# A change to a kernel

A Trainium2 kernel in raw Bass. Each change is traced through the code before it is run; then its result is given, and at the end why.

## The inputs

From the reference program:

~~~python
D_MODEL = 1024
BATCH = 1
SEQ = 256
DEPTH = 1
DEC_BATCH = 1
DEC_SEQ = 64
PAST_LEN = 128
CHUNK = 64
QBLOCK = 128
GLA_HEADS = 4
GLA_DK = D_MODEL // 8
GLA_DV = D_MODEL // 4
GLA_LOW_RANK = 16
GLA_TAU = 16.0
SB_HEADS = 16
SB_DH = D_MODEL // SB_HEADS
N_GROUPS = 4
EXPERTS_PER_GROUP = 8
N_EXPERTS = N_GROUPS * EXPERTS_PER_GROUP
TOP_K_IN_GROUP = 2
EXPERT_FF = D_MODEL // 2
DEEPNORM_ALPHA = (2.0 * DEPTH) ** 0.25
DEEPNORM_BETA = (8.0 * DEPTH) ** -0.25
LN_EPS = 1e-5
GLA_QK = GLA_HEADS * GLA_DK
GLA_V = GLA_HEADS * GLA_DV
SB_W = SB_HEADS * SB_DH
IN_SPLITS = (GLA_QK, GLA_QK, GLA_V, GLA_V, GLA_LOW_RANK, SB_W, SB_W, SB_W, D_MODEL, D_MODEL)
IN_WIDTH = sum(IN_SPLITS)
IN_OFFSETS = tuple(int(o) for o in np.cumsum(IN_SPLITS)[:-1])
kernel_name = "streaming_gla_stickbreak_hmoe"
~~~

The reference program's inputs, by name, type and shape:

~~~text
x_prompt: float32 [1, 256, 1024]
x_sample: float32 [1, 64, 1024]
cache_sb_k: float32 [1, 1, 128, 16, 64]
cache_sb_v: float32 [1, 1, 128, 16, 64]
state_gla: float32 [1, 1, 4, 128, 256]
c_prompt: float32 [1, 1024]
c_sample: float32 [1, 1024]
w_cond: float32 [1, 1024, 6144]
b_cond: float32 [1, 6144]
w_in: float32 [1, 1024, 8208]
w_gla_a2: float32 [1, 16, 512]
b_gla_a: float32 [1, 512]
gla_norm_g: float32 [1, 4, 256]
w_branch_a: float32 [1, 1024, 1024]
w_branch_b: float32 [1, 1024, 1024]
w_out: float32 [1, 1024, 1024]
ln1_g: float32 [1, 1024]
ln1_b: float32 [1, 1024]
w_group: float32 [1, 1024, 4]
b_group: float32 [1, 4]
w_router: float32 [1, 1024, 32]
b_router: float32 [1, 32]
w_exp_gate: float32 [1, 32, 1024, 512]
w_exp_up: float32 [1, 32, 1024, 512]
w_exp_down: float32 [1, 32, 512, 1024]
ln2_g: float32 [1, 1024]
ln2_b: float32 [1, 1024]
~~~

## The kernel

This version passes the check below. Parts that the changes do not touch are left out, as marked.

~~~python
from contextlib import ExitStack
import concourse.bass as bass
from concourse import mybir
F32 = mybir.dt.float32
BF16 = mybir.dt.bfloat16
I32 = mybir.dt.int32
ALU = mybir.AluOpType
ACT = mybir.ActivationFunctionType
AXX = mybir.AxisListType.X
P = 128
D = 1024
KT = D // P
SEQ, DSEQ, PAST = 256, 64, 128
T = SEQ + DSEQ
TR = (128, 128, 64)
TC = (slice(0, 128), slice(128, 256), slice(256, 320))
GH, DK, DV = 4, 128, 256
SH, SD = 16, 64
# ... lines 19 to 31 left out
ROUNDS = -(-T // SLOTS) - 1
CB = 512
CW = KT * CB
# ... lines 35 to 56 stand in the diff
    ctx = ExitStack()
    with ctx:
        def sb(name, shape, dt=F32, stack=ctx):
            return stack.enter_context(nc.sbuf_tensor(name, shape, dt))
        def sem(name):
            return ctx.enter_context(nc.semaphore(name))
        ident = sb("ident", [P, P])
# ... lines 64 to 74 left out
        tokval = sb("tokval", [P, 3])
        half_base = sb("half_base", [P, 1])
        valid = sb("valid", [P, 3])
# ... lines 78 to 86 stand in the diff
        rstd = sb("rstd", [P, 12])
        wts = sb("wts", [P, 2, 3])
        ring = [sb(f"ring{i}", [P, CW]) for i in range(DENSE_RING)]
        s1 = ExitStack()
        levels = sb("levels", [P, LEVELS, P], F32, s1)
        qa = sb("qa", [P, GH, T], F32, s1)
        ka = sb("ka", [P, GH, T], F32, s1)
        la = sb("la", [P, 3, 512], F32, s1)
        pd = [sb(f"pd{i}", [P, GH, T], F32, s1) for i in range(2)]
        bt = sb("bt", [P, GH, T], F32, s1)
        va = sb("va", [P, 3, D], F32, s1)
# ... lines 98 to 103 stand in the diff
        on = sb("on", [P, 3, D], F32, s1)
        obT = sb("obT", [P, KT, T], F32, s1)
        ckT = sb("ckT", [P, KT, P], F32, s1)
        cv = sb("cv", [P, D], F32, s1)
        qb = sb("qb", [P, KT, T], F32, s1)
        kb = sb("kb", [P, KT, T + 64], F32, s1)
        vb = sb("vb", [P, 3, D], F32, s1)
        ab = [sb(f"ab{i}", [P, 512], F32, s1) for i in range(2)]
        sp_ = [sb(f"sp{i}", [P, 512], F32, s1) for i in range(2)]
        wgt = [sb(f"wgt{i}", [P, 512], F32, s1) for i in range(2)]
        w_lra = sb("w_lra", [P, KT, RANK], F32, s1)
        lraT = ab[1][0:32, 0:T]
        wa2 = sp_[1][0:32, :]
        rows = ab[0][:, 0:P]
        xt = vb
        xn = on
        ck = wgt
        ke = pd[0]
        ket = la
        s1.close()
        s2 = ExitStack()
        ga = sb("ga", [P, KT, T], F32, s2)
        gta = sb("gta", [P, KT, T], F32, s2)
        gtb = sb("gtb", [P, KT, T], F32, s2)
# ... lines 128 to 130 left out
        s2.close()
# ... lines 132 to 136 left out
        s3.close()
        ring += [sb(f"ring{i}", [P, CW]) for i in range(DENSE_RING, RING)]
        x1 = sb("x1", [P, 3, D])
# ... lines 140 to 163 left out
        xrow = sb("xrow", [P, CB])
        xg = sb("xg", [P, 4, 2, SLOTS])
        gs = sb("gs", [P, FF])
        he = sb("he", [P, FT, SLOTS])
        ystage = [sb(f"ystage{i}", [P, CB]) for i in range(2)]
        comb = [ring[6 + t // 2][:, (t % 2) * 2 * D:(t % 2 + 1) * 2 * D] for t in range(3)]
# ... lines 170 to 176 stand in the diff
            norm_ready norm_t h2_ready lg_ps lg_ready ex_in ex_out rank_in rank_ps pos_ready hb_t hb_ready
            flag_ready xr_ps pick_ready plan_ps plan_ready gfr_in gfr_ps gf_ready onehot_ready gather_ps xrow_ready
            xg_t xg_ready gu_ps gs_ready hrow_ready he_t he_ready down_ps ys_ready scattered0 scattered1 comb_in0 comb_in1 comb_in2
            vcol_ready pcol_ready fin_ready stored act_chain dve_chain pool_chain gla_stored rstd_ready nrm_sum
            pe_passed pool_passed""".split()
        S = {n: sem(n) for n in names}
        chunk_in = [sem(f"chunk_in{i}") for i in range(RING)]
        class Chain:
            def __init__(self, eng, s):
                self.eng, self.s, self.n = eng, s, 0
            def add(self, ins):
                self.n += 1
                return ins.then_inc(self.s, 1)
# ... lines 190 to 204 stand in the diff
        def expert_use(s, turn):
            before = len(range(s, ND, DENSE_RING)) if s < DENSE_RING else 0
            return 16 * (before + turn + 1)
        SRC = {"cond": a["w_cond"][0], "in": a["w_in"][0], "ba": a["w_branch_a"][0], "bb": a["w_branch_b"][0],
# ... lines 209 to 211 left out
        def _(sp):
            def expert_chunk(e, q, slot):
                s = chunk_in[slot]
                dst = ring[slot]
                if q < 2:
                    w = (a["w_exp_gate"], a["w_exp_up"])[q][0]
                    src = w[bass.ds(e, 1)].rearrange("e (k p) n -> p (e k) n", p=P)
                    sp.dma_start(dst[:, :].rearrange("p (k n) -> p k n", k=KT), src).then_inc(s, 16)
                else:
                    src = a["w_exp_down"][0][bass.ds(e, 1)].rearrange("e (k p) n -> p (e k) n", p=P)
                    sp.dma_start(dst[:, :].rearrange("p (k n) -> p k n", k=FT), src).then_inc(s, 16)
            for i, (name, c0) in enumerate(DENSE):
                if i >= DENSE_RING:
                    sp.wait_ge(*consumed(i - DENSE_RING))
                src = SRC[name].rearrange("(k p) n -> p k n", p=P)[:, :, c0:c0 + CB]
                sp.dma_start(ring[i % DENSE_RING][:, :].rearrange("p (k n) -> p k n", k=KT), src)\
# ... lines 228 to 258 left out
        def _(pool):
            ch = Chain(pool, S["pool_chain"])
            def select(t, pattern, base, cm, fill, op=ALU.is_ge):
                ch.done()
                ch.add(pool.affine_select(out=t, in_=t, compare_op=op, fill=fill, base=base, pattern=pattern,
                                          channel_multiplier=cm))
            ch.add(pool.memset(ident[:, :], 0.0))
# ... lines 266 to 271 stand in the diff
            for t, v in ((ones[:, :], 1.0), (neg_ones[:, :], -1.0),
                         (neg_tri[:, :], -1.0), (tri_strict[:, :], 1.0), (tri_tau[:, :], 1.0 / TAU),
                         (ident_b[:, :], 0.0), (mask_sb[:, :], 0.0), (valid[:, :], 1.0),
                         (levels[:, :, :], 1.0), (kb[:, :, T:T + 64], 0.0)):
# ... lines 276 to 293 left out
            def iota(dst, width, pattern, base, cm):
                ch.done()
# ... lines 296 to 317 left out
            pool.nop().then_inc(S["const_ready"], 1)
# ... lines 319 to 330 left out
            pool.dma_start(x1[:, 0:2, :], a["x_prompt"][0].rearrange("(t p) d -> p t d", p=P)).then_inc(S["x1_in"], 16)
            pool.dma_start(x1[0:64, 2, :], a["x_sample"][0]).then_inc(S["x1_in"], 16)
            pool.dma_start(w_route[:, :, 0:NG], a["w_group"][0].rearrange("(k p) n -> p k n", p=P)).then_inc(S["x1_in"], 16)
            pool.dma_start(w_route[:, :, NG:NG + E], a["w_router"][0].rearrange("(k p) n -> p k n", p=P)).then_inc(S["x1_in"], 16)
            pool.dma_start(b_route[:, 0:NG], a["b_group"]).then_inc(S["x1_in"], 16)
            pool.dma_start(b_route[:, NG:NG + E], a["b_router"]).then_inc(S["x1_in"], 16)
            for j in range(KT):
                pool.wait_ge(S["taken_dve"], KT + j + 1)
                pool.tensor_tensor(merged[:, j, :], merged[:, j, :], gtb[:, j, :], ALU.add).then_inc(S["merged_ready"], 1)
            pool.dma_start(ln1[:, 0, :], a["ln1_g"][0].partition_broadcast(P)).then_inc(S["vecs_in"], 16)
            pool.dma_start(ln1[:, 1, :], a["ln1_b"][0].partition_broadcast(P)).then_inc(S["vecs_in"], 16)
# ... lines 342 to 366 left out
            for t in range(3):
                n = TR[t]
                pool.dma_start(comb[t][0:n, :], ybuf[4 * P * t:4 * P * t + 4 * n, :].rearrange("(p k) d -> p (k d)", k=4))\
                    .then_inc(S[f"comb_in{t}"], 16)
            pool.dma_start(ln2[:, 0, :], a["ln2_g"][0].partition_broadcast(P)).then_inc(S["vecs_in"], 16)
            pool.dma_start(ln2[:, 1, :], a["ln2_b"][0].partition_broadcast(P)).then_inc(S["vecs_in"], 16)
        @block.scalar
# ... lines 374 to 386 stand in the diff
            act.dma_start(s0[:, :, :], a["state_gla"][0, 0].rearrange("h k v -> k h v")).then_inc(S["misc_in"], 16)
            act.dma_start(cv[:, :], a["cache_sb_v"][0, 0].rearrange("s h d -> s (h d)")).then_inc(S["misc_in"], 16)
# ... lines 389 to 415 stand in the diff
                elif name == "qb":
                    ins = X.activation(qb[:, i, :], src[:, 0:T], ACT.Copy, scale=SD ** -0.5)
                elif name == "ka":
                    ins = X.activation(ka[:, i, :], src[:, 0:T], ACT.Copy)
                elif name == "kb":
                    ins = X.activation(kb[:, i, 0:T], src[:, 0:T], ACT.Copy)
                elif name in ("va", "vb"):
                    dst = va if name == "va" else vb
                    c, t = divmod(i, 3)
                    ins = X.activation(dst[0:TR[t], t, c * CB:c * CB + CB], src[0:TR[t], :], ACT.Copy)
                else:
                    dst = {"ga": ga, "gta": gta, "gtb": gtb}[name]
# ... lines 428 to 433 stand in the diff
                ch.add(X.activation(la[0:n, t, :], bank[3 + t][0:n, :], ACT.Abs))
                ch.done()
                ch.add(X.activation(la[0:n, t, :], la[0:n, t, :], ACT.Exp, scale=-1.0))
                ch.done()
                X.activation(la[0:n, t, :], la[0:n, t, :], ACT.Ln, bias=1.0).then_inc(S["exp_ready"], 1)
            take("lra", 0)
            for i in range(4):
                take("qa", i)
            for t in range(3):
                log_gate(t)
            for i in range(4):
                take("ka", i)
            for i in range(6):
                take("va", i)
            def level_exp(n):
                act.wait_ge(S["dec_ready"], n)
                c = T if n < 7 else SEQ
                X.activation(pd[n % 2][:, :, 0:c], pd[n % 2][:, :, 0:c], ACT.Exp).then_inc(S["exp_ready"], 1)
# ... lines 452 to 457 stand in the diff
                    act.wait_ge(S["lev_ps"], LEVELS + 1)
                    for h in range(GH):
                        X.activation(pd[0][:, h, 0:SEQ], bt[:, h, 0:SEQ], ACT.Exp, scale=-1.0, bias=bt[:, h, SEQ - 1:SEQ])
# ... lines 461 to 467 stand in the diff
                act.wait_ge(S["st_ready"], p + 1)
                act.dma_start(out["gla_state_prompt"][0, 0].rearrange("h k v -> k h v")[:, 2 * p:2 * p + 2, :],
                              sp_[p][:, :].rearrange("p (h v) -> p h v", h=2)).then_inc(S["gla_stored"], 16)
            for p in range(2):
                act.wait_ge(S["st_ready"], p + 3)
                act.dma_start(out["gla_state_sample"][0, 0].rearrange("h k v -> k h v")[:, 2 * p:2 * p + 2, :],
                              ab[p][:, :].rearrange("p (h v) -> p h v", h=2)).then_inc(S["gla_stored"], 16)
            act.wait_ge(S["nrm_sum"], 2)
            rsqrt(0, 12)
            def soft(h):
                b = ab[h % 2]
# ... lines 479 to 481 left out
                ch.add(X.activation(b[:, :], bank[5 + h % 3][:, :], ACT.Abs))
                ch.done()
                ch.add(X.activation(b[:, :], b[:, :], ACT.Exp, scale=-1.0))
                ch.done()
                X.activation(b[:, :], b[:, :], ACT.Ln, bias=1.0).then_inc(S["l_ready"], 1)
            def weights(h):
                act.wait_ge(S["rest_ready"], h + 1)
                X.activation(wgt[h % 2][:, :], bank[5 + h % 3][:, :], ACT.Exp).then_inc(S["w_ready"], 1)
            gates = [(n, i) for n in ("ga", "gta", "gtb") for i in range(8)]
            done = 0
            act.wait_ge(S["go_ps"], 6)
            act.wait_ge(S["gla_stored"], 16 * 6)
            for i in range(SH + 1):
                if i < SH:
                    soft(i)
                if i >= 1:
# ... lines 498 to 503 stand in the diff
                ch.add(X.activation(src[:, :, :], src[:, :, :], ACT.Sigmoid))
            X.activation(ga[:, :, :], ga[:, :, :], ACT.Silu).then_inc(S["sig_ready"], 1)
# ... lines 506 to 508 left out
            for n in range(2):
                act.wait_ge(S["nrm_sum"], 3 + n)
                rsqrt(0, 3)
            act.wait_ge(S["ex_in"], 1)
            X.activation(r4[1][:, :, :], r4[0][:, :, :], ACT.Exp).then_inc(S["ex_out"], 1)
            act.wait_ge(S["ex_in"], 2)
            X.activation(r1[:, 5, :], r1[:, 4, :], ACT.Exp).then_inc(S["ex_out"], 1)
            def rows_of(n):
                act.wait_ge(S["gather_ps"], n + 1)
                X.activation(xrow[:, :], bank[0][:, :], ACT.Copy).then_inc(S["xrow_ready"], 1)
            def silu(n):
                act.wait_ge(S["gu_ps"], n + 1)
                X.activation(gs[SLOTS:P, :], bank[1][0:SLOTS, :], ACT.Silu).then_inc(S["gs_ready"], 1)
            def rows_out(n, b, before):
# ... lines 523 to 525 left out
                X.activation(ystage[b][:, :], bank[3][:, :], ACT.Copy).then_inc(S["ys_ready"], 1)
# ... lines 527 to 549 left out
            act.wait_ge(S["nrm_sum"], 5)
            rsqrt(0, 3)
            for t in range(3):
                act.wait_ge(S["fin_ready"], t + 1)
                dst = out["y_prompt"][0][t * P:t * P + P, :] if t < 2 else out["y_sample"][0]
                act.dma_start(dst, x1[0:TR[t], t, :]).then_inc(S["stored"], 16)
            act.wait_ge(S["stored"], 16 * 5)
        @block.tensor
        def _(pe):
            mm = nc.tensor.matmul
            cur = [0]
            def chunk():
                i = cur[0]
                pe.wait_ge(chunk_in[i % DENSE_RING], dense_use(i))
                cur[0] += 1
                return ring[i % DENSE_RING][:, :].rearrange("p (k n) -> p k n", k=KT)
# ... lines 566 to 591 stand in the diff
                if n >= PROJ_BANKS:
                    who = GROUPS[n - PROJ_BANKS][2]
                    pe.wait_ge(S["taken_act" if who == "act" else "taken_dve"], taken_count(n - PROJ_BANKS, who))
                return bank[n % PROJ_BANKS]
# ... lines 596 to 601 stand in the diff
                    state["w"] = chunk()
                b = free_bank()
                for k in range(KT):
                    last = mm(b[:, 0:T], state["w"][:, k, (i % 4) * P:(i % 4 + 1) * P], rhs[:, k, :],
                              start=(k == 0), stop=(k == KT - 1))
                close(last)
            def tok(i, lhs):
                if i % 3 == 0:
                    state["w"] = chunk()
                b = free_bank()
                t = i % 3
                for k in range(KT):
                    last = mm(b[0:TR[t], :], lhs[:, k, TC[t]], state["w"][:, k, :], start=(k == 0), stop=(k == KT - 1))
                close(last)
            pe.wait_ge(S["h_dve"], KT // 2)
            pe.wait_ge(S["h_act"], KT // 2)
            pe.wait_ge(S["lra_in"], 48)
            b = free_bank()
            for k in range(KT):
                last = mm(b[0:RANK, 0:T], w_lra[:, k, :], hT[:, k, :], start=(k == 0), stop=(k == KT - 1))
# ... lines 622 to 628 stand in the diff
                    .then_inc(S["xla_ps"], 1)
            for i in range(4):
                feat(i, hT)
            for i in range(3):
                tok(i, hT)
            pe.wait_ge(S["la_ready"], 3)
            for h in range(GH):
                b = bank[3 + h]
                hs = slice(h * DK, h * DK + DK)
                mm(b[:, 0:SEQ], la[:, 0, hs], tri_tau[:, :], start=True, stop=False, skip_group_check=True)
                mm(b[:, 128:SEQ], la[:, 1, hs], tri_tau[:, 0:P], start=False, stop=True, skip_group_check=True)
                mm(b[:, SEQ:T], la[0:64, 2, hs], tri_tau[0:64, 0:64], start=False, stop=True, skip_group_check=True)\
                    .then_inc(S["b_ps"], 1)
            for i in range(3, 6):
                tok(i, hT)
            def level(n):
                lhs, rhs = (ka, qa) if n == 0 else (pd[n % 2], pd[n % 2])
                if n:
                    pe.wait_ge(S["pd_ready"], n)
                else:
                    pe.wait_ge(S["b_ready"], 1)
                if n == LEVELS:
                    for h in range(GH):
                        last = mm(bank[6][:, h * P:h * P + P], lhs[:, h, TC[0]], rhs[:, h, TC[1]], start=True, stop=True)
# ... lines 653 to 656 left out
                for h in range(GH):
                    for t in range(2):
                        last = mm(bank[3 + t][:, h * P:h * P + P], lhs[:, h, TC[t]], rhs[:, h, TC[t]], start=True, stop=True)
                    if n < 7:
                        last = mm(bank[5][0:64, h * 64:h * 64 + 64], lhs[:, h, SEQ:T], rhs[:, h, SEQ:T], start=True, stop=True)
                last.then_inc(S["lev_ps"], 1)
            def second(i):
                if i < 16:
# ... lines 665 to 670 stand in the diff
                    level(i // 2)
            pe.wait_ge(S["ke_ready"], 1)
            pe.wait_ge(S["lev_taken"], LEVELS + 1)
            for t in range(3):
                n = TR[t]
                for h in range(GH):
                    last = nc.tensor.transpose(bank[3 + t][0:n, h * P:h * P + P], ke[:, h, TC[t]], ident[:, :])
                last.then_inc(S["ke_t"], 1)
            pe.wait_ge(S["misc_in"], 64)
            for j in range(KT):
                last = nc.tensor.transpose(bank[6 + j // 4][:, (j % 4) * P:(j % 4 + 1) * P],
                                           ck[j // 4][:, (j % 4) * P:(j % 4 + 1) * P], ident[:, :])
# ... lines 683 to 685 left out
            for p in range(2):
                b = bank[6 + p]
                for h in (2 * p, 2 * p + 1):
                    c = slice((h % 2) * DV, (h % 2 + 1) * DV)
                    hv = slice(h * DV, h * DV + DV)
                    for t in range(2):
                        last = mm(b[:, c], ket[:, t, h * DK:h * DK + DK], va[:, t, hv], start=(t == 0), stop=(t == 1))
# ... lines 693 to 734 left out
            def rest(h):
# ... lines 736 to 738 left out
                mm(z[:, 128:256], neg_ones[:, :], s[:, 256:384], start=False, stop=False, skip_group_check=True)
                mm(z[:, 384:448], neg_ones[:, :], s[:, 448:512], start=False, stop=True, skip_group_check=True)\
                    .then_inc(S["rest_ready"], 1)
            def attend(h):
                j, r, w = h // 2, slice(64 * (h % 2), 64 * (h % 2) + 64), wgt[h % 2]
                b, hd = bank[3 + j % 2], slice(h * SD, h * SD + SD)
# ... lines 745 to 747 left out
                elif h % 2 == 0:
                    pe.wait_ge(S["o_taken"], j - 1)
                mm(b[r, 0:256], vb[:, 0, hd], w[:, 0:256], start=True, stop=False, skip_group_check=True)
                mm(b[r, 128:256], vb[:, 1, hd], w[:, 256:384], start=False, stop=True, skip_group_check=True)
                mm(b[r, 256:T], cv[:, hd], w[:, 384:448], start=False, stop=False, skip_group_check=True)
                last = mm(b[r, 256:T], vb[0:64, 2, hd], w[0:64, 448:512], start=False, stop=True, skip_group_check=True)
                if h % 2:
                    last.then_inc(S["o_ready"], 1)
            done = 0
            for i in range(SH + 2):
# ... lines 758 to 760 left out
                    rest(i - 1)
                if i >= 2:
# ... lines 763 to 768 stand in the diff
                b = bank[5 + n % 3]
                if n >= 3:
                    pe.wait_ge(S["kb_tok"], n - 2)
                elif n == 0:
                    pe.wait_ge(S["w_ready"], SH)
                for j in range(4):
# ... lines 775 to 781 stand in the diff
                if j >= 2:
                    pe.wait_ge(S["oa_ready"], j - 1)
                else:
                    pe.wait_ge(S["o_taken"], KT)
                for t in range(3):
                    n = TR[t]
                    last = nc.tensor.transpose(b[:, TC[t]], on[0:n, t, j * P:j * P + P], ident[0:n, 0:n])
# ... lines 789 to 797 left out
            for n in range(6):
                t, c = divmod(n, 2)
                b = bank[5 + n % 3]
                pe.wait_ge(S["taken_dve"], 2 * KT + 4 * c + 4)
                if n >= 3:
                    pe.wait_ge(S["gm_added"], n - 2)
                for j in range(4):
                    last = nc.tensor.transpose(b[0:TR[t], j * P:j * P + P], gmT[:, 4 * c + j, TC[t]], ident[:, :])
                last.then_inc(S["gm_t"], 1)
            for n in range(2 * KT):
                g_, j = divmod(n, KT)
# ... lines 809 to 823 left out
            pe.wait_ge(S["x1_in"], 96)
            for t in range(3):
# ... lines 826 to 828 left out
                mm(lo, ones[0:1, 0:TR[t]], b_route[:, :], start=False, stop=True).then_inc(S["lg_ps"], 1)
# ... lines 830 to 873 left out
            def gate_up(n, s, turn):
# ... lines 875 to 877 left out
                for k in range(KT):
                    for q in range(2):
                        last = mm(bank[1][64 * q:64 * q + 64, :], xg[:, k % 4, k // 4, :],
                                  ring[s + q][:, k * FF:k * FF + FF], start=(k == 0), stop=(k == KT - 1),
                                  skip_group_check=True)
# ... lines 883 to 934 left out
        def _(dve):
            V = nc.vector
            ch = Chain(dve, S["dve_chain"])
            def tile_stats(i0, src, n):
                for c in range(2):
                    ch.add(V.bn_stats(stats[0:n, i0, 6 * c:6 * c + 6], src[:, c * 512:c * 512 + 512]))
                ch.done()
                return V.bn_aggr(mv[0:n, i0, :], stats[0:n, i0, :])
            dve.wait_ge(S["const_ready"], 1)
            dve.wait_ge(S["x_in"], 32)
            for t in range(3):
                last = tile_stats(t, xt[0:TR[t], t, :], TR[t])
            last.then_inc(S["nrm_sum"], 1)
            dve.wait_ge(S["silu_ready"], 1)
            ch.add(V.tensor_copy(cols[:, :], bank[7][:, 0:72]))
            dve.wait_ge(S["rstd_ready"], 1)
            for t in range(3):
                n = TR[t]
                V.tensor_scalar(xn[0:n, t, :], xt[0:n, t, :], mv[0:n, t, 0:1], rstd[0:n, t:t + 1], ALU.subtract,
                                ALU.mult).then_inc(S["xn_ready"], 1)
# ... lines 955 to 967 stand in the diff
                dve.wait_ge(S["xn_t"], k + 1)
                for g_, c in ((0, slice(0, SEQ)), (1, slice(SEQ, T))):
                    last = V.tensor_scalar(hT[:, k, c], bank[3 + k % 2][:, c], mod[:, KT + k, g_:g_ + 1],
                                           mod[:, k, g_:g_ + 1], ALU.mult, ALU.add)
                last.then_inc(S["h_dve"], 1)
            for t in range(3):
                n = TR[t]
                dve.wait_ge(S["exp_ready"], t + 1)
                V.scalar_tensor_tensor(out=la[0:n, t, :], in0=bank[3 + t][0:n, :], scalar=0.0, in1=la[0:n, t, :],
                                       op0=ALU.min, op1=ALU.subtract).then_inc(S["la_ready"], 1)
            dve.wait_ge(S["b_ps"], GH)
            for h in range(GH):
                last = V.tensor_copy(bt[:, h, :], bank[3 + h][:, 0:T])
            last.then_inc(S["b_ready"], 1)
            def halves(t, n):
# ... lines 983 to 986 left out
                v = t[:, :, 0:SEQ].rearrange("p h (b c) -> p h b c", c=size)
# ... lines 988 to 995 left out
            def decayed(n):
                dl, dr, _ = halves(pd[n % 2], n)
                dve.wait_ge(S["exp_ready"], 3 + n)
                V.tensor_tensor(dl, dl, halves(ka, n)[0], ALU.mult)
                V.tensor_tensor(dr, dr, halves(qa, n)[1], ALU.mult).then_inc(S["pd_ready"], 1)
            def masked(n):
# ... lines 1002 to 1008 left out
                for t in range(2):
                    dst = acc[:, t, :, :] if n == 0 else mtmp[:, t, :].rearrange("p (h t) -> p h t", h=GH)
                    last = V.tensor_tensor(dst, bank[3 + t][:, :].rearrange("p (h t) -> p h t", h=GH),
                                           mask.to_broadcast([P, GH, P]), ALU.mult)
                if n < 7:
                    dst = acc[0:64, 2, :, 0:64] if n == 0 else mtmp_s[:, :, :]
                    last = V.tensor_tensor(dst, bank[5][0:64, 0:256].rearrange("p (h t) -> p h t", h=GH),
                                           levels[0:64, n, 0:64].unsqueeze(1).to_broadcast([64, GH, 64]), ALU.mult)
# ... lines 1017 to 1023 stand in the diff
            masked(0)
            for n in range(2, LEVELS + 1):
                decayed(n)
                masked(n - 1)
                if n < LEVELS:
                    log_decay(n + 1)
# ... lines 1030 to 1036 stand in the diff
                dve.wait_ge(S["ke_t"], t + 1)
                V.tensor_copy(ket[0:TR[t], t, :], bank[3 + t][0:TR[t], :]).then_inc(S["ket_ready"], 1)
            dve.wait_ge(S["ck_t"], 1)
            for c in range(2):
                V.tensor_copy(ckT[:, 4 * c:4 * c + 4, :].rearrange("p k s -> p (k s)"), bank[6 + c][:, :]).then_inc(S["ck_ready"], 1)
            for p in range(2):
                dve.wait_ge(S["st_ps"], p + 1)
                V.tensor_copy(sp_[p][:, :], bank[6 + p][:, :]).then_inc(S["st_ready"], 1)
# ... lines 1045 to 1051 stand in the diff
                t, p = divmod(n, 2)
                m = TR[t]
                dve.wait_ge(S["go_ps"], n + 1)
                V.tensor_copy(on[0:m, t, p * 512:p * 512 + 512], bank[5 + n % 3][0:m, :])
                for h in range(2):
                    ins = V.bn_stats(stats[0:m, 4 * t + 2 * p + h, 0:6], bank[5 + n % 3][0:m, h * DV:h * DV + DV])
                ins.then_inc(S["go_ready"], 1)
            dve.wait_ge(S["go_ready"], 6)
            ch.done()
            for i in range(12):
                m = TR[i // 4]
                ch.add(V.bn_aggr(mv[0:m, i, :], stats[0:m, i, 0:6]))
            ch.done()
            ch.add(V.tensor_tensor(mv[:, :, 0], mv[:, :, 0], mv[:, :, 0], ALU.mult))
            ch.done()
            V.tensor_tensor(mv[:, :, 1], mv[:, :, 1], mv[:, :, 0], ALU.add).then_inc(S["nrm_sum"], 1)
            def soft_sum(h):
# ... lines 1069 to 1071 left out
                V.scalar_tensor_tensor(out=sp_[h % 2][:, :], in0=bank[5 + h % 3][:, :], scalar=0.0, in1=ab[h % 2][:, :],
# ... lines 1073 to 1078 left out
            for i in range(SH + 2):
                if i < SH:
                    soft_sum(i)
                if i == 2:
                    dve.wait_ge(S["rstd_ready"], 2)
                    for n in range(12):
                        t, h = divmod(n, GH)
                        m = TR[t]
                        v = on[0:m, t, h * DV:h * DV + DV]
                        last = V.tensor_scalar(v, v, rstd[0:m, n:n + 1], None, ALU.mult)
                    last.then_inc(S["on_ready"], 1)
                if i >= 3 and i % 2 == 1:
                    take_o((i - 3) // 2)
            for n in range(6):
# ... lines 1093 to 1106 stand in the diff
                V.tensor_tensor(merged[:, j, :], bank[n % PROJ_BANKS][:, 0:T], gta[:, j, :], ALU.mult).then_inc(S["taken_dve"], 1)
            for j in range(KT):
                n = g0 + 8 + j
                dve.wait_ge(S["proj_ready"], n + 1)
                V.tensor_tensor(gtb[:, j, :], bank[n % PROJ_BANKS][:, 0:T], gtb[:, j, :], ALU.mult).then_inc(S["taken_dve"], 1)
            dve.wait_ge(S["mod_ready"], 2)
            for j in range(KT):
                n = g0 + 16 + j
                src = bank[n % PROJ_BANKS]
                dve.wait_ge(S["proj_ready"], n + 1)
                if j == 0:
                    dve.wait_ge(S["merged_ready"], KT)
                V.tensor_scalar(gmT[:, j, 0:SEQ], src[:, 0:SEQ], mod[:, 16 + j, 0:1], None, ALU.mult)
                V.tensor_scalar(gmT[:, j, SEQ:T], src[:, SEQ:T], mod[:, 16 + j, 1:2], None, ALU.mult)\
                    .then_inc(S["taken_dve"], 1)
            dve.wait_ge(S["x1_in"], 96)
            for n in range(6):
                t, c = divmod(n, 2)
                m = TR[t]
# ... lines 1126 to 1129 left out
            for n in range(2 * KT):
                g_, j = divmod(n, KT)
# ... lines 1132 to 1136 left out
                V.tensor_scalar(diag[:, :], ident[:, :], mod[:, 40 + j, g_:g_ + 1], None, ALU.mult).then_inc(S["gfr_in"], 1)
# ... lines 1138 to 1141 left out
            def norm_stats():
                for t in range(3):
                    last = tile_stats(t, x1[0:TR[t], t, :], TR[t])
                last.then_inc(S["nrm_sum"], 1)
# ... lines 1146 to 1156 left out
            dve.wait_ge(S["vecs_in"], 32)
            dve.wait_ge(S["rstd_ready"], 3)
# ... lines 1159 to 1162 left out
            dve.wait_ge(S["rstd_ready"], 4)
# ... lines 1164 to 1177 left out
            for t in range(3):
                V.tensor_copy(lg[0:TR[t], t, :], bank[0][0:TR[t], 40 * t:40 * t + NG + E]).then_inc(S["lg_ready"], 1)
            for n in range(6):
                t, c = divmod(n, 2)
                dve.wait_ge(S["hb_t"], n + 1)
                V.tensor_copy(hf[0:TR[t], t, c * 512:c * 512 + 512], bank[5 + n % 3][0:TR[t], :]).then_inc(S["hb_ready"], 1)
# ... lines 1184 to 1236 left out
            def one_hots(n, e, shift):
# ... lines 1238 to 1241 left out
                src = pos[:, :, bass.ds(e, 1)].rearrange("p t e -> p (t e)")
                if shift is None:
                    V.tensor_copy(pcol[:, :], src).then_inc(S["pcol_ready"], 1)
                else:
                    V.tensor_scalar(pcol[:, :], src, shift, None, ALU.subtract).then_inc(S["pcol_ready"], 1)
# ... lines 1247 to 1302 left out
            dve.wait_ge(S["vecs_in"], 64)
            dve.wait_ge(S["rstd_ready"], 5)
            for ins in affine_norm(ln2):
                ins.then_inc(S["fin_ready"], 1)
# ... lines 1307 to 1328 left out
~~~

## The check

Each version is built for the chip and then run in the instruction-level simulator with its race detector on. The run must end, and the outputs must be finite and agree with the reference within bounds. A version can fail by a data race, a semaphore race, a deadlock, NaN or inf, wrong values, a read of memory that it has not written, or a refusal by the build. The simulator fills memory that was never written with NaN and refuses most reads of bytes that still belong to an earlier tile. The race detector takes semaphore waits and drains, with what follows from them, as order. Queue order serves between TensorE's matmuls and transposes, except in the row-tile case below; on another engine it does not order a compute instruction's write after an earlier compute instruction's read, whatever the distance. It also counts as data races, when nothing orders them, two engines on one PSUM bank and 32-partition quadrant, reads included; two matmuls from different row tiles of one tiling mode into one bank and quadrant; and two Pool instructions in which different Q7 cores both read or both write the same 16 partitions, the cores being counted from each operand's start partition. A wait on an engine's compute instruction covers its earlier compute instructions. Most reads of SBUF or PSUM bytes last written under another tensor's name are refused, padding included.

## Change 1, to the kernel above

~~~diff
--- before.py
+++ after.py
@@ -35,22 +35,49 @@
 DENSE_RING = 3
 RING = 9
 LEVELS = 8
-def dense_chunks():
-    order = [("cond", c * CB) for c in range(4)]
-    for name, first, n in (("qa", 0, 1), ("ka", 512, 1), ("va", 1024, 2), ("qb", 3088, 2), ("kb", 4112, 2),
-                           ("vb", 5136, 2), ("ga", 2048, 2), ("gta", 6160, 2), ("gtb", 7184, 2)):
-        order += [("in", first + c * CB) for c in range(n)]
-    order += [("cond", c * CB) for c in range(4, 12)]
-    order += [("ba", 0), ("ba", CB), ("bb", 0), ("bb", CB), ("out", 0), ("out", CB)]
-    return order
-DENSE = dense_chunks()
+def projection_groups():
+    groups, chunks = [], []
+    def chunk(matrix, col):
+        chunks.append((matrix, col))
+        return len(chunks) - 1
+    def cond(c, part):
+        groups.append(("c" + part, c, "act", chunk("cond", c * CB) if part == "r" else len(chunks) - 1))
+    def stretch(items, first_cond, last_cond):
+        c, per = first_cond, 4
+        for i, (name, j, col) in enumerate(items):
+            per = 3 if name == "vb" else 4
+            if j % per == 0:
+                w = chunk("in", col + j // per * CB)
+            groups.append((name, j, "act", w))
+            if c > first_cond and j % per == 0 and groups[-2][0] == "cr":
+                cond(c - 1, "t")
+            if j % per == per - 1 and c < last_cond:
+                cond(c, "r")
+                c += 1
+    for c in range(4):
+        cond(c, "r")
+        cond(c, "t")
+    groups.append(("lra", 0, "act", len(chunks) - 1))
+    for name, first, n, per in (("qa", 0, 4, 4), ("ka", 512, 4, 4), ("va", 1024, 6, 3)):
+        for i in range(n):
+            if i % per == 0:
+                w = chunk("in", first + i // per * CB)
+            groups.append((name, i, "act", w))
+    stretch([("qb", i, 3088) for i in range(8)] + [("kb", i, 4112) for i in range(8)]
+            + [("vb", i, 5136) for i in range(6)], 4, 9)
+    stretch([("ga", i, 2048) for i in range(8)] + [("gta", i, 6160) for i in range(8)]
+            + [("gtb", i, 7184) for i in range(8)], 9, 12)
+    for name in ("ba", "bb", "out"):
+        for i in range(8):
+            if i % 4 == 0:
+                w = chunk(name, i // 4 * CB)
+            groups.append((name, i, "dve", w))
+    return groups, chunks
+GROUPS, DENSE = projection_groups()
 ND = len(DENSE)
-GROUPS = [("lra", 0, "act")]
-for _name, _n in (("qa", 4), ("ka", 4), ("va", 6), ("qb", 8), ("kb", 8), ("vb", 6), ("ga", 8), ("gta", 8), ("gtb", 8)):
-    GROUPS += [(_name, _i, "act") for _i in range(_n)]
-for _name in ("ba", "bb", "out"):
-    GROUPS += [(_name, _i, "dve") for _i in range(8)]
 PROJ_BANKS = 3
+def group_index(name, i):
+    return [g[:2] for g in GROUPS].index((name, i))
 def taken_count(upto, engine):
     return sum(g[2] == engine for g in GROUPS[:upto + 1])
 def build(nc, a, out):
@@ -78,9 +105,9 @@
         q_iota = sb("q_iota", [P, 2])
         x_iota = sb("x_iota", [P, EXTRA])
         cols = sb("cols", [P, 72])
-        silu_c = sb("silu_c", [P, 2, KT])
+        silu_c = sb("silu_c", [P, KT, 32])
         mod = sb("mod", [P, 6 * KT, 2])
-        small = sb("small", [P, 64])
+        total = sb("total", [P, GH])
         eps_col = sb("eps_col", [P, 1])
         stats = sb("stats", [P, 12, 12])
         mv = sb("mv", [P, 12, 2])
@@ -98,6 +125,7 @@
         acc = sb("acc", [P, 3, GH, P], F32, s1)
         cross = sb("cross", [P, GH, P], F32, s1)
         s0 = sb("s0", [P, GH, DV], F32, s1)
+        crow = sb("crow", [P, P], F32, s1)
         mtmp = sb("mtmp", [P, 2, 512], F32, s1)
         mtmp_s = sb("mtmp_s", [DSEQ, GH, DSEQ], F32, s1)
         hT = sb("hT", [P, KT, T], F32, s1)
@@ -170,7 +198,7 @@
         ln2 = ring[8][:, 0:2 * D].rearrange("p (a d) -> p a d", a=2)
         ybuf = nc.dram_tensor("expert_rows", [4 * T, CB], F32, kind="Internal").ap()
         bank = [ctx.enter_context(nc.psum_tensor(f"bank{i}", [P, 512], F32)) for i in range(8)]
-        names = """const_ready rows_in x_in lra_in misc_in vecs_in x1_in cols_t silu_ready cond_done mod_ready xn_ready xn_t h_dve h_act proj_ready taken_act taken_dve xla_ps la_ready b_ps b_ready
+        names = """const_ready rows_in x_in lra_in misc_in vecs_in x1_in cols_t silu_ready mod_ready xn_ready xn_t h_dve h_act proj_ready taken_act taken_dve xla_ps la_ready b_ps b_ready
             dec_ready exp_ready pd_ready lev_ps lev_taken lev_added kd_ready ke_ready ke_t ket_ready
             st_ps st_ready qe_ready go_ps go_ready ck_t ck_ready z_ready l_ready sp_ready rest_ready w_ready
             o_ready o_taken kb_t kb_tok on_ready on_t oa_ready sig_ready merged_ready gm_t gm_added
@@ -190,15 +218,7 @@
             def done(self):
                 self.eng.wait_ge(self.s, self.n)
         def consumed(i):
-            name = DENSE[i][0]
-            if name == "cond":
-                return S["cond_done"], sum(c[0] == "cond" for c in DENSE[:i + 1])
-            groups = 1
-            for c in DENSE[:i + 1]:
-                if c[0] != "cond":
-                    token_major = c[0] == "in" and (1024 <= c[1] < 2048 or 5136 <= c[1] < 6160)
-                    groups += 3 if token_major else 4
-            return S["proj_ready"], groups
+            return S["proj_ready"], max(n for n, g in enumerate(GROUPS) if g[3] == i) + 1
         USED = ("gu_ps", "gu_ps", "down_ps")
         def dense_use(i):
             return 16 * (i // DENSE_RING + 1)
@@ -266,6 +286,7 @@
             ch.add(pool.memset(eps_col[:, :], EPS))
             ch.add(pool.memset(lraT, 1.0))
             ch.add(pool.memset(mv[:, :, :], 1.0))
+            ch.add(pool.memset(silu_c[:, :, :], 0.0))
             select(ident[:, :], [[-1, P]], 0, 1, 1.0, ALU.not_equal)
             ch.done()
             pool.nop().then_inc(S["const_ready"], 1)
@@ -374,13 +395,13 @@
         def _(act):
             ch = Chain(act, S["act_chain"])
             X = nc.scalar
-            act.dma_start(xt[:, 0:2, :], a["x_prompt"][0].rearrange("(t p) d -> p t d", p=P)).then_inc(S["x_in"], 16)
-            act.dma_start(xt[0:64, 2, :], a["x_sample"][0]).then_inc(S["x_in"], 16)
-            act.wait_ge(S["const_ready"], 1)
             act.dma_start(rows[0:8, :], a["c_prompt"].rearrange("a (k p) -> (a k) p", p=P)).then_inc(S["rows_in"], 16)
             act.dma_start(rows[8:16, :], a["c_sample"].rearrange("a (k p) -> (a k) p", p=P)).then_inc(S["rows_in"], 16)
             act.dma_start(rows[16:64, :], a["b_cond"].rearrange("a (k p) -> (a k) p", p=P)).then_inc(S["rows_in"], 16)
             act.dma_start(rows[64:72, :], a["gla_norm_g"].rearrange("a h (j p) -> (a h j) p", p=P)).then_inc(S["rows_in"], 16)
+            act.dma_start(xt[:, 0:2, :], a["x_prompt"][0].rearrange("(t p) d -> p t d", p=P)).then_inc(S["x_in"], 16)
+            act.dma_start(xt[0:64, 2, :], a["x_sample"][0]).then_inc(S["x_in"], 16)
+            act.wait_ge(S["const_ready"], 1)
             act.dma_start(w_lra[:, :, :], a["w_in"][0].rearrange("(k p) n -> p k n", p=P)[:, :, 3072:3088]).then_inc(S["lra_in"], 16)
             act.dma_start(wa2[0:RANK, :], a["w_gla_a2"][0]).then_inc(S["lra_in"], 16)
             act.dma_start(wa2[RANK:RANK + 1, :], a["b_gla_a"]).then_inc(S["lra_in"], 16)
@@ -389,27 +410,19 @@
             act.dma_start(ck[0][:, :], a["cache_sb_k"][0, 0].rearrange("s h d -> s (h d)")[:, 0:512]).then_inc(S["misc_in"], 16)
             act.dma_start(ck[1][:, :], a["cache_sb_k"][0, 0].rearrange("s h d -> s (h d)")[:, 512:D]).then_inc(S["misc_in"], 16)
             act.wait_ge(S["cols_t"], 1)
-            X.activation(silu_c[:, :, :], bank[7][:, 0:16].rearrange("p (g k) -> p g k", g=2), ACT.Silu).then_inc(S["silu_ready"], 1)
-            def rsqrt(i0, n):
-                ch.add(X.activation(rstd[:, i0:i0 + n], mv[:, i0:i0 + n, 1], ACT.Ln, bias=eps_col[:, 0:1]))
-                ch.done()
-                X.activation(rstd[:, i0:i0 + n], rstd[:, i0:i0 + n], ACT.Exp, scale=-0.5).then_inc(S["rstd_ready"], 1)
-            act.wait_ge(S["nrm_sum"], 1)
-            rsqrt(0, 3)
-            act.wait_ge(S["mod_ready"], 1)
-            for k in range(1, KT, 2):
-                act.wait_ge(S["xn_t"], k + 1)
-                for g_, c in ((0, slice(0, SEQ)), (1, slice(SEQ, T))):
-                    last = X.activation(hT[:, k, c], bank[3 + k % 2][:, c], ACT.Identity, bias=mod[:, k, g_:g_ + 1],
-                                        scale=mod[:, KT + k, g_:g_ + 1])
-                last.then_inc(S["h_act"], 1)
+            X.activation(silu_c[:, :, 0:2], bank[7][:, 0:16].rearrange("p (g k) -> p k g", g=2), ACT.Silu).then_inc(S["silu_ready"], 1)
             g = [0]
             def take(name, i):
                 n = g[0]
                 assert GROUPS[n][:2] == (name, i)
                 src = bank[n % PROJ_BANKS]
                 act.wait_ge(S["proj_ready"], n + 1)
-                if name == "lra":
+                if name == "cr":
+                    ins = X.activation(crow[:, :], src[:, 0:P], ACT.Copy)
+                elif name == "ct":
+                    ins = X.activation(mod[:, 4 * i:4 * i + 4, :], src[:, 0:P].rearrange("p (m c) -> p m c", c=32)[:, :, 0:2],
+                                       ACT.Copy)
+                elif name == "lra":
                     ins = X.activation(lraT[0:RANK, :], src[0:RANK, 0:T], ACT.Copy)
                 elif name == "qa":
                     ins = X.activation(qa[:, i, :], src[:, 0:T], ACT.Copy, scale=DK ** -0.5)
@@ -428,6 +441,27 @@
                     ins = X.activation(dst[:, i, :], src[:, 0:T], ACT.Copy)
                 ins.then_inc(S["taken_act"], 1)
                 g[0] += 1
+            def take_cond(first, n):
+                for c in range(first, first + n):
+                    take("cr", c)
+                    take("ct", c)
+            def conds():
+                while GROUPS[g[0]][0] in ("cr", "ct"):
+                    take(*GROUPS[g[0]][:2])
+            def rsqrt(i0, n):
+                ch.add(X.activation(rstd[:, i0:i0 + n], mv[:, i0:i0 + n, 1], ACT.Ln, bias=eps_col[:, 0:1]))
+                ch.done()
+                X.activation(rstd[:, i0:i0 + n], rstd[:, i0:i0 + n], ACT.Exp, scale=-0.5).then_inc(S["rstd_ready"], 1)
+            act.wait_ge(S["nrm_sum"], 1)
+            rsqrt(0, 3)
+            take_cond(0, 4)
+            act.wait_ge(S["mod_ready"], 1)
+            for k in range(1, KT, 2):
+                act.wait_ge(S["xn_t"], k + 1)
+                for g_, c in ((0, slice(0, SEQ)), (1, slice(SEQ, T))):
+                    last = X.activation(hT[:, k, c], bank[3 + k % 2][:, c], ACT.Identity, bias=mod[:, k, g_:g_ + 1],
+                                        scale=mod[:, KT + k, g_:g_ + 1])
+                last.then_inc(S["h_act"], 1)
             def log_gate(t):
                 n = TR[t]
                 act.wait_ge(S["xla_ps"], t + 1)
@@ -452,6 +486,7 @@
             second = [("qb", i) for i in range(8)] + [("kb", i) for i in range(8)] + [("vb", i) for i in range(6)]
             for i, (name, j) in enumerate(second):
                 take(name, j)
+                conds()
                 if i % 2 == 1 and i // 2 < LEVELS:
                     level_exp(i // 2 + 1)
                 if i == 19:
@@ -461,7 +496,7 @@
                         X.activation(pd[0][:, h, SEQ:T], bt[:, h, SEQ:T], ACT.Exp, scale=-1.0, bias=bt[:, h, T - 1:T])
                         last = X.activation(pd[1][:, h, 0:DSEQ], bt[:, h, SEQ:T], ACT.Exp)
                     last.then_inc(S["kd_ready"], 1)
-            act.wait_ge(S["taken_act"], taken_count(GROUPS.index(("vb", 5, "act")), "act"))
+            act.wait_ge(S["taken_act"], taken_count(group_index("vb", 5), "act"))
             act.dma_start(out["sb_v_prompt"][0, 0].rearrange("(t p) h d -> p t (h d)", p=P), vb[:, 0:2, :]).then_inc(S["gla_stored"], 16)
             act.dma_start(out["sb_v_sample"][0, 0].rearrange("s h d -> s (h d)"), vb[0:64, 2, :]).then_inc(S["gla_stored"], 16)
             for p in range(2):
@@ -498,6 +533,7 @@
                     weights(i - 1)
                 while done < min(len(gates), (i + 1) * 3 // 2):
                     take(*gates[done])
+                    conds()
                     done += 1
             act.wait_ge(S["taken_act"], g[0])
             for src in (gta, gtb):
@@ -566,26 +602,6 @@
             pe.wait_ge(S["const_ready"], 1)
             pe.wait_ge(S["rows_in"], 64)
             nc.tensor.transpose(bank[7][:, 0:72], rows[0:72, :], ident[0:72, 0:72]).then_inc(S["cols_t"], 1)
-            def cond(n_chunks, first):
-                for c in range(n_chunks):
-                    w = chunk()
-                    for m in range(4):
-                        j = first + 4 * c + m
-                        for k in range(KT):
-                            last = mm(bank[6][:, 2 * j:2 * j + 2], w[:, k, m * P:m * P + P], silu_c[:, :, k],
-                                      start=(k == 0), stop=(k == KT - 1))
-                    last.then_inc(S["cond_done"], 1)
-            pe.wait_ge(S["silu_ready"], 1)
-            cond(4, 0)
-            pe.wait_ge(S["xn_ready"], 3)
-            for k in range(KT):
-                b = bank[3 + k % 2]
-                if k >= 2:
-                    pe.wait_ge(S["h_act" if k % 2 else "h_dve"], k // 2)
-                for t in range(3):
-                    n = TR[t]
-                    last = nc.tensor.transpose(b[:, TC[t]], xn[0:n, t, k * P:k * P + P], ident[0:n, 0:n])
-                last.then_inc(S["xn_t"], 1)
             g = [0]
             def free_bank():
                 n = g[0]
@@ -596,6 +612,35 @@
             def close(ins):
                 g[0] += 1
                 ins.then_inc(S["proj_ready"], 1)
+            def cond_rows():
+                w = chunk()
+                b = free_bank()
+                for k in range(KT):
+                    for m in range(4):
+                        last = mm(b[32 * m:32 * m + 32, 0:P], silu_c[:, k, :], w[:, k, m * P:m * P + P], start=(k == 0),
+                                  stop=(k == KT - 1), skip_group_check=True)
+                close(last)
+            def cond_turn():
+                n = max(i for i in range(g[0]) if GROUPS[i][0] == "cr")
+                pe.wait_ge(S["taken_act"], taken_count(n, "act"))
+                b = free_bank()
+                close(nc.tensor.transpose(b[:, 0:P], crow[:, :], ident[:, :]))
+            def conds():
+                while GROUPS[g[0]][0] in ("cr", "ct"):
+                    (cond_rows if GROUPS[g[0]][0] == "cr" else cond_turn)()
+            pe.wait_ge(S["silu_ready"], 1)
+            for c in range(4):
+                cond_rows()
+                cond_turn()
+            pe.wait_ge(S["xn_ready"], 3)
+            for k in range(KT):
+                b = bank[3 + k % 2]
+                if k >= 2:
+                    pe.wait_ge(S["h_act" if k % 2 else "h_dve"], k // 2)
+                for t in range(3):
+                    n = TR[t]
+                    last = nc.tensor.transpose(b[:, TC[t]], xn[0:n, t, k * P:k * P + P], ident[0:n, 0:n])
+                last.then_inc(S["xn_t"], 1)
             state = {}
             def feat(i, rhs):
                 if i % 4 == 0:
@@ -622,7 +667,7 @@
             close(last)
             for i in range(4):
                 feat(i, hT)
-            pe.wait_ge(S["taken_act"], 1)
+            pe.wait_ge(S["taken_act"], taken_count(group_index("lra", 0), "act"))
             pe.wait_ge(S["const_ready"], 2)
             for t in range(3):
                 mm(bank[3 + t][0:TR[t], :], lraT[0:RANK + 1, TC[t]], wa2[0:RANK + 1, :], start=True, stop=True)\
@@ -665,6 +710,7 @@
                     feat(i % 8, hT)
                 else:
                     tok(i - 16, hT)
+                conds()
             for i in range(22):
                 second(i)
                 if i % 2 == 1 and i // 2 <= LEVELS:
@@ -763,6 +809,7 @@
                     attend(i - 2)
                 while done < min(24, (i + 1) * 3 // 2):
                     feat(done % 8, hT)
+                    conds()
                     done += 1
             for n in range(6):
                 t, c = divmod(n, 2)
@@ -775,7 +822,6 @@
                     last = nc.tensor.transpose(b[0:TR[t], j * P:j * P + P], kb[:, 4 * c + j, TC[t]], ident[:, :])
                 last.then_inc(S["kb_t"], 1)
             pe.wait_ge(S["kb_tok"], 6)
-            cond(8, 16)
             pe.wait_ge(S["on_ready"], 1)
             for j in range(KT):
                 b = bank[3 + j % 2]
@@ -955,13 +1001,12 @@
             def take_mod(first, n):
                 ch.done()
                 for g_ in range(2):
-                    ch.add(V.tensor_tensor(mod[:, first:first + n, g_],
-                                           bank[6][:, 2 * first:2 * (first + n)].rearrange("p (j g) -> p j g", g=2)[:, :, g_],
+                    ch.add(V.tensor_tensor(mod[:, first:first + n, g_], mod[:, first:first + n, g_],
                                            cols[:, 16 + first:16 + first + n], ALU.add))
                 ch.done()
                 s = 8 if first == 0 else 32
                 V.tensor_scalar(mod[:, s:s + 8, :], mod[:, s:s + 8, :], 1.0, None, ALU.add).then_inc(S["mod_ready"], 1)
-            dve.wait_ge(S["cond_done"], 4)
+            dve.wait_ge(S["taken_act"], taken_count(group_index("ct", 3), "act"))
             take_mod(0, 16)
             dve.wait_ge(S["mod_ready"], 1)
             for k in range(0, KT, 2):
@@ -1017,7 +1062,7 @@
                 last.then_inc(S["lev_taken"], 1)
             dve.wait_ge(S["const_ready"], 2)
             dve.wait_ge(S["b_ready"], 1)
-            dve.wait_ge(S["taken_act"], 9)
+            dve.wait_ge(S["taken_act"], taken_count(group_index("ka", 3), "act"))
             log_decay(1)
             log_decay(2)
             decayed(1)
@@ -1030,7 +1075,7 @@
             masked(LEVELS)
             dve.wait_ge(S["kd_ready"], 1)
             V.tensor_tensor(ke[:, :, :], ke[:, :, :], ka[:, :, :], ALU.mult).then_inc(S["ke_ready"], 1)
-            ch.add(V.tensor_copy(small[:, 8:12], pd[1][:, :, DSEQ - 1]))
+            ch.add(V.tensor_copy(total[:, :], pd[1][:, :, DSEQ - 1]))
             ch.done()
             V.tensor_tensor(pd[1][:, :, 0:DSEQ], pd[1][:, :, 0:DSEQ], qa[:, :, SEQ:T], ALU.mult).then_inc(S["qe_ready"], 1)
             for t in range(3):
@@ -1045,7 +1090,7 @@
             for p in range(2):
                 dve.wait_ge(S["st_ps"], 3 + p)
                 for h in (2 * p, 2 * p + 1):
-                    last = V.scalar_tensor_tensor(out=ab[p][:, (h % 2) * DV:(h % 2 + 1) * DV], in0=s0[:, h, :], scalar=small[:, 8 + h:9 + h],
+                    last = V.scalar_tensor_tensor(out=ab[p][:, (h % 2) * DV:(h % 2 + 1) * DV], in0=s0[:, h, :], scalar=total[:, h:h + 1],
                                                   in1=bank[3 + p][:, (h % 2) * DV:(h % 2 + 1) * DV], op0=ALU.mult, op1=ALU.add)
                 last.then_inc(S["st_ready"], 1)
             for n in range(6):
@@ -1093,14 +1138,14 @@
                 t, c = divmod(n, 2)
                 dve.wait_ge(S["kb_t"], n + 1)
                 V.tensor_copy(kbtok[0:TR[t], t, c * 512:c * 512 + 512], bank[5 + n % 3][0:TR[t], :]).then_inc(S["kb_tok"], 1)
-            dve.wait_ge(S["cond_done"], 12)
+            dve.wait_ge(S["taken_act"], taken_count(group_index("ct", 11), "act"))
             take_mod(16, 32)
             dve.wait_ge(S["sig_ready"], 1)
             for j in range(KT):
                 dve.wait_ge(S["on_t"], j + 1)
                 V.scalar_tensor_tensor(out=oaT[:, j, :], in0=bank[3 + j % 2][:, 0:T], scalar=cols[:, 64 + j:65 + j],
                                        in1=ga[:, j, :], op0=ALU.mult, op1=ALU.mult).then_inc(S["oa_ready"], 1)
-            g0 = GROUPS.index(("ba", 0, "dve"))
+            g0 = group_index("ba", 0)
             for j in range(KT):
                 n = g0 + j
                 dve.wait_ge(S["proj_ready"], n + 1)
~~~

### Trace

1. The hunks in order.
 - Constants: `projection_groups()` builds GROUPS and DENSE together, with "cr"/"ct" groups for the conditioning; `group_index` is new.
 - Allocation: `silu_c` 64 to 1024 bytes, `small` (256) to `total` (16), new `crow` (512) inside s1 between `s0` and `mtmp`.
 - Semaphores: `cond_done` removed; `consumed` reads `proj_ready`.
 - Pool: memset of `silu_c`.
 - ACT: row DMAs move ahead of the `const_ready` wait; `silu_c[:, :, 0:2]`; `take` gains "cr" and "ct"; `rsqrt` and the hT loop move below `take`.
 - PE: `cond` on bank 6 becomes `cond_rows`/`cond_turn` in banks 0 to 2, interleaved.
 - DVE: `take_mod` adds in place on `mod`; counts move to `taken_act`; `small` becomes `total`.

2. Group order. The first stretch starts c=4: after qb3 comes cr4, after qb4 ct4; cr5 after qb7, ct5 after kb0; cr6 after kb3, ct6 after kb4; cr7 after kb7, ct7 after vb0; cr8 after vb2, ct8 after vb3. Then c=9 stops it. The second gives cr9 after ga3, ct9 after ga4, cr10 after ga7, ct10 after gta0, cr11 after gta3, ct11 after gta4. That is twelve conds, with 12+16+6 = 34 chunks, so ND still matches `expert_use`.

3. Ring. Is a chunk reloaded while in use? `consumed(i)` takes the last group carrying chunk i. For chunk 0 that is ct0, n=1, so `proj_ready` 2. The qb4 chunk also carries ct4, but qb7 is later, so the maximum covers it. `state["w"]` is separate from the `w` in `cond_rows`. PE calls `chunk()` in list order. Ordered.

4. `cond_rows`. Stationary `silu_c[:, k, :]` is 128x32, moving 128x128, output `b[32 * m:32 * m + 32, 0:P]`. Four interleaved groups share a bank, each with `start=(k == 0)`. The Trainium skill's PSUM page gives the clearing region as bank by written quadrant, and each m has its own quadrant. K=128 means one row tile. Columns 2 to 31 of `silu_c` are zero from Pool, and ACT waits `const_ready` before filling columns 0 and 1. All 128 rows of `crow` are written before the transpose.

5. Values. `crow[32m+g, col]` transposes to `b[col, 32m+g]`; "ct" picks c=0:2 into `mod[:, 4*i+m, g]`. Bias column 16+first+j agrees. `silu_c` uses "p (g k) -> p k g", with rows 0:8 prompt and 8:16 sample. Correct. DVE waits for ct3, eight takes, and later ct11.

6. `crow` reuse. ACT writes cr, PE waits `taken_act` for it, the transpose closes, and ACT's "ct" waits `proj_ready` before its next cr. Closed both ways.

7. Deadlock? Early: ACT needs `nrm_sum` 1, which DVE raises before `silu_ready`; DVE's xn then needs only `rstd_ready`. PE ct0 waits for ACT's take of cr0. At PE trip 4, ct4 needs cr4 taken; ACT takes cr4 after qb3, before `level_exp(2)`. ACT's trip-1 `level_exp(1)` needs only `dec_ready` 1. At trip 16, ct7 needs cr7, taken after kb7 before `level_exp(8)`. At trip 19 ACT waits `lev_ps` 9, raised by level 8 at PE trip 17. No cycle appears.

8. Moved DMAs. `rows` is `ab[0]`; the printed Pool memsets touch `ab[1]` through `lraT`, not `ab[0]`. All 72 rows are filled. Nothing is found.

9. Does moving s1 tensors by 512 bytes change overlays? Offsets from the end of ring2, in bytes before the change: levels 4096, qa 9216, ka 14336, la 20480, pd 30720, bt 35840, va 48128, acc 54272, cross 56320, s0 60416, mtmp 64512, mtmp_s 65536, hT 75776, on 88064, obT 98304 (each figure an end). After `s3.close()`, rings 3 to 8 take 6 x 16384 = 98304 bytes, and `x1` starts at 98304. So `x1` previously began exactly where `obT` ended. With `crow`, `obT` runs from 88576 to 98816, so its last 512 bytes, `obT[:, 7, 192:320]`, lie under `x1[:, 0, 0:128]`.

10. When is `x1` written? Pool issues `pool.dma_start(x1[:, 0:2, :], ...)` before the loop `pool.wait_ge(S["taken_dve"], KT + j + 1)`. That loop adds the second branch's products, the "bb" groups, whose DVE takes follow the eight "ba" takes. The `obT` name and the attention path make it the natural moving operand of "bb"; the exact line is among those left out. Each bb matmul group contracts over all eight k slices, so slice 7 is read eight times.

11. Is the DMA held back until bb ends? The guards just before it are left out. The printed order argues against such a guard: a wait for all of bb there would leave the per-j waits of the following loop with nothing to stagger. Guards for the old overlay (ckT, cv, qb) need only the end of attention. The DMA then writes `x1` while PE is still to read `obT`. PE's printed `x1_in` wait stands after the projections, so no visible wait orders these accesses.

12. The other side of the shift. `crow` itself lies at 60416 to 60928, past ga, gta and gtb (30720). The unseen s2 tensors may cover it; the visible users of that period, kbtok, oaT and merged, are written after ct11 on PE. `total` is written before use through the chain and covers four heads. Permanent growth is about 960-240 bytes plus 512 in s1; the base total cannot be formed.

13. Forecast. The conditioning rewrite holds in banks, counts and values. The leading fault is the 512-byte overlap of `x1` with the tail of `obT`: a Pool DMA write and TensorE reads of the same bytes without order. A refused read under another name is the second form of the same fault, and a space refusal is a smaller possibility. The residual doubt is an unseen guard before the DMA. A data race is the expected first failure.

Verdict before the run: it fails with a data race (chance of passing: 22 in 100).

### Result

The version failed with a data race.

~~~text
RaceCondition: Single-core race (core 0)
READ(obT) without proper synchronization with prior op WRITE(x1) that updates x1_in to 16, but this READ only waited on x1_in >= 0. The prior op is SDMA packets on SWDGE queue 0 (qPoolDynamic) engines 0,1,2,3,4,5,6,7,8,9,10,11,12,13,14,15 (#0 on engine 0).
Prior Instruction I-421 :  PL DMACopy wait:S[gla_stored]>=96 out=[dt.float32@x1_set:[[3072, 128], [1024, 2], [1, 1024]]] in=[dt.float32@in_x_prompt_set:[[1024, 128], [131072, 2], [1, 1024]]] queue=qPoolDynamic mode=Copy oob_is_err=True cce_op=AluOpType.bypass single_packet=False ant_dge_precooked=False  update:S[x1_in]+=16
Current Instruction I-2720 :  PE Matmult out=[dt.float32@bank0_set:[[512, 128], [1, 320]]] in=[dt.float32@obT_set+2240:[[2560, 128], [1, 320]], dt.float32@ring0_set+3584:[[4096, 128], [1, 128]]] start_tensor_calc=False stop_tensor_calc=True tile_size=(128, 128) tile_position=(0, 0)  update:S[proj_ready]++1
~~~

## Trying a fix

Steps 9 to 11 found it. `x1` is written by PL I-421; PE I-2720 reads `obT_set+2240`, which is 7 * 320, hence slice 7, while waiting only for x1_in >= 0. Allocating `crow` after `obT` returns `obT` to its old end, where `x1` begins.

~~~diff
--- before.py
+++ after.py
@@ -126,5 +126,4 @@
         cross = sb("cross", [P, GH, P], F32, s1)
         s0 = sb("s0", [P, GH, DV], F32, s1)
-        crow = sb("crow", [P, P], F32, s1)
         mtmp = sb("mtmp", [P, 2, 512], F32, s1)
         mtmp_s = sb("mtmp_s", [DSEQ, GH, DSEQ], F32, s1)
@@ -132,4 +131,5 @@
         on = sb("on", [P, 3, D], F32, s1)
         obT = sb("obT", [P, KT, T], F32, s1)
+        crow = sb("crow", [P, P], F32, s1)
         ckT = sb("ckT", [P, KT, P], F32, s1)
         cv = sb("cv", [P, D], F32, s1)
~~~

`obT` ends at 98304 again, so the overlap goes and both space totals stay. `crow` lies under `x1[:, 0, 0:128]`, beside `cv`; a DMA held until `attend(15)` has read `cv` also follows the earlier PE read of `crow` for ct11. Tensors behind `crow` keep their offsets from the failing run, which reached the bb matmuls. A later fault hidden by the first, from the interleaved conditioning or left-out overlays, is the remaining risk. Chance of passing: 85 in 100.

The patched version passed the check.

The run confirms that the reported race is gone and the space suffices; the patched version was not run on a chip. The patch cures the overlap and adds no wait, giving up nothing of the change. `crow` is not directly "beside `cv`": `ckT` lies between them. That the `x1` load is held until `attend(15)` is a guess at left-out guards; the pass agrees with it but does not show which wait does it.

## Why change 1 failed

Before the change `obT` ended exactly where `x1` begins. That adjacency, and no wait, protected the TensorE reads of `obT` from the Pool load of `x1`.

The deciding rule is the one the check applies: a read of bytes that a DMA writes must be ordered after that DMA's completion, or the write after the read. The Trainium skill's page on DMA makes the completion semaphore the sign that data has landed. A chip would be exposed too: the load can replace attention values before the matmul reads them (not run on a chip).

The trace in hindsight. The forecast was right, and step 9 decided it. Step 10 called it natural that "bb" reads `obT`; the message confirms a TensorE matmul on `obT` but does not name the group, so "bb" stays likely. Step 11 rested on left-out guards; the message shows a `gla_stored` wait on the DMA, and the pair is reported as unordered. The pass of the patched version settles step 12's doubts on space and on the other overlays for its placement of `crow` behind `obT`, in the simulator only.

To carry over. When a tensor is added inside a scoped stack whose space later tensors reuse, recompute the end offsets of everything after it against the later allocations. Buffers that merely touched may now overlap without a wait between them.
